# A change to a kernel

A Trainium2 kernel in raw Bass. Each change is traced through the code before it is run; then its result is given, and at the end why.

## The inputs

From the reference program:

~~~python
D_MODEL = 1024
BATCH = 1
SEQ = 512
DEPTH = 2
DEC_BATCH = 8
DEC_SEQ = 16
PAST_LEN = 1024
CHUNK = 64
N_MIXERS = 2
N_GLA_LAYERS = (DEPTH + 1) // 2
N_GDN_LAYERS = DEPTH // 2
DEEPNORM_ALPHA = (2.0 * DEPTH) ** 0.25
DEEPNORM_BETA = (8.0 * DEPTH) ** -0.25
LN_EPS = 1e-5
RMS_EPS = 1e-6
L2_EPS = 1e-6
FFN_RES = 0.5
GLA_HEADS = 4
GLA_DK = D_MODEL // 2 // GLA_HEADS
GLA_DV = D_MODEL // GLA_HEADS
GLA_GATE_RANK = 16
GLA_GATE_TAU = 16.0
GLA_QK_W = GLA_HEADS * GLA_DK
GLA_V_W = GLA_HEADS * GLA_DV
GLA_IN = 2 * GLA_QK_W + 2 * GLA_V_W
GDN_HEAD_DIM = 128
GDN_QK_HEADS = D_MODEL // GDN_HEAD_DIM
GDN_V_HEADS = 2 * GDN_QK_HEADS
GDN_KEY_W = GDN_QK_HEADS * GDN_HEAD_DIM
GDN_VAL_W = GDN_V_HEADS * GDN_HEAD_DIM
GDN_CONV = 4
GDN_CONV_DIM = 2 * GDN_KEY_W + GDN_VAL_W
GDN_IN = GDN_CONV_DIM + GDN_VAL_W + 2 * GDN_V_HEADS
D_FF = ((8 * D_MODEL // 3 + 127) // 128) * 128
kernel_name = 'hybrid_gla_gdn_macaron_stream_step'
~~~

The reference program's inputs, by name, type and shape:

~~~text
x_prompt: float32 [1, 512, 1024]
x_sample: float32 [8, 16, 1024]
state_gla: float32 [8, 1, 4, 128, 256]
state_gdn: float32 [8, 1, 16, 128, 128]
state_gdn_conv: float32 [8, 1, 3, 4096]
ln_g: float32 [2, 3, 1024]
ln_b: float32 [2, 3, 1024]
ffn1_w_gu: float32 [2, 1024, 5632]
ffn1_w_d: float32 [2, 2816, 1024]
ffn2_w_gu: float32 [2, 1024, 5632]
ffn2_w_d: float32 [2, 2816, 1024]
gla_w_in: float32 [1, 1024, 3072]
gla_w_a1: float32 [1, 1024, 16]
gla_w_a2: float32 [1, 16, 512]
gla_b_a: float32 [1, 512]
gla_norm_g: float32 [1, 256]
gla_w_o: float32 [1, 1024, 1024]
gdn_w_in: float32 [1, 1024, 6176]
gdn_conv_w: float32 [1, 4, 4096]
gdn_a_log: float32 [1, 16]
gdn_dt_bias: float32 [1, 16]
gdn_norm_g: float32 [1, 128]
gdn_w_o: float32 [1, 2048, 1024]
~~~

## The kernel

This version passes the check below. Parts that the changes do not touch are left out, as marked.

~~~python
from contextlib import ExitStack
import numpy as np
import concourse.bass as bass
from concourse import mybir
F32 = mybir.dt.float32
F32R = mybir.dt.float32r
U32 = mybir.dt.uint32
ALU = mybir.AluOpType
ACT = mybir.ActivationFunctionType
P = 128
D = 1024
KT = D // P
SEQ = 512
STREAMS, SLEN = 8, 16
TOK = SEQ + STREAMS * SLEN
TT = TOK // P
HALF = TOK // 2
# ... lines 18 to 39 left out
PLAN = [("ffn", 0), ("gla", 0), ("ffn", 1), ("ffn", 2), ("gdn", 0), ("ffn", 3)]
CH_FFN = 2 * FT + len(GROUPS) * KT
CH_GLA = GLA_HEADS * 6 + KT
CH_GDN = 2 * (GDN_KH // 2 * 6 + KT)
N_CHUNKS = sum({"ffn": CH_FFN, "gla": CH_GLA, "gdn": CH_GDN}[kind] for kind, _ in PLAN)
# ... lines 45 to 62 left out
    for at, n in ((C_L128, P), (C_L64, GLA_CHUNK), (C_L16, SLEN)):
# ... lines 64 to 80 left out
def build(nc, wstream, x_in, consts, ln_cols, w_a1, w_a2, b_a, norm_cols, w_ab, a_dt, conv_w, hist_in,
          gla_s, gdn_s, y_out, gla_p_out, gdn_p_out, hist_out, gla_s_out, gdn_s_out):
    with ExitStack() as ctx:
        def sb(name, shape, dt=F32):
            return ctx.enter_context(nc.sbuf_tensor(name, shape, dt))
        x = sb("x", [P, KT, TOK])
        xh = sb("xh", [P, KT, TOK], F32R)
        xl = sb("xl", [P, KT, TOK], F32R)
        hh = sb("hh", [P, 8, TOK], F32R)
        hl = sb("hl", [P, 8, TOK], F32R)
        raw = sb("raw", [P, 2, D])
# ... lines 92 to 103 left out
        work = sb("work", [P, 16384])
        gem = ctx.enter_context(nc.psum_tensor("gem", [P, 2, 2, 512], F32))
        msc = ctx.enter_context(nc.psum_tensor("msc", [P, 4, 512], F32))
        def view(at, *shape):
            n = int(np.prod(shape))
            v = work[:, at:at + n]
            if len(shape) == 1:
                return v
            names = "abcd"[:len(shape)]
            return v.rearrange(f"p ({' '.join(names)}) -> p {' '.join(names)}",
                               **{k: s for k, s in zip(names[1:], shape[1:])})
        def const(at, n=P):
            return cs[:, at:at + n]
        ident, ones = const(C_ID), const(C_ONES)
        ident_r, neg_r = cr[:, 0, :], (cr[:, 1, :], cr[:, 2, :])
        neg_in = view(16 * TOK, 2 * P)
        def over_tiles(m, n):
            return m.unsqueeze(1).broadcast_to([P, n, P])
        class Signal:
            def __init__(self, name, per=1, by=1, before=0):
                self.sem = ctx.enter_context(nc.semaphore(name))
                self.per, self.by = per, by
                self.before = before
            def at(self, step, j=0):
                return (number(step) * self.per + (j + 1 + self.before)) * self.by
        class Tile:
            def __init__(self, b, per, i, j):
                self.n = i * per + (b + j)
                self.half = i * (per // 2) + (b + j) // 2
        def tile(b, per, i, j):
            return b + per * i + j if isinstance(i, int) else Tile(b, per, i, j)
        def number(T):
            return T.n if isinstance(T, Tile) else T
        def half(T):
            return T // 2 if isinstance(T, int) else T.half
        loaded = [Signal("chunk_loaded_even", by=16), Signal("chunk_loaded_odd", by=16)]
        hi_ready = Signal("chunk_hi_ready")
        lo_ready = Signal("chunk_lo_ready")
# ... lines 142 to 160 stand in the diff
        N_IN = 4
        def tail_start(ph):
            n = PLAN.index(ph) + 1
            return (base[PLAN[n]] if n < len(PLAN) else N_CHUNKS) - KT
        def by_k(ap):
            return ap.rearrange("p (k n) -> p k n", k=KT)
        spare = {}
        for ph in PLAN:
            for e in range(2):
                cols = slice(HALF + e * P, HALF + (e + 1) * P)
                for c in (tail_start(ph) + 2 + e, tail_start(ph) + 6 + e):
                    spare[c] = (xh[:, :, cols], xl[:, :, cols])
                if ph != PLAN[0]:
                    top = slice(8 * TOK - (2 - e) * D, 8 * TOK - (1 - e) * D)
                    spare[base[ph] + 2 + e] = tuple(by_k(v[:].rearrange("p k n -> p (k n)")[:, top]) for v in (hh, hl))
        def hi_slot(c):
            return spare[c][0] if c in spare else by_k(wh[:, c % 2, :])
        def lo_slot(c):
            return spare[c][1] if c in spare else by_k(wl[:, c % 2, :])
        def pe_tile(pe, T, par, kts, rh, rl, before=None, k0=0):
            if T >= 2:
                pe.wait_ge(evacuated[par].sem, evacuated[par].at(half(T) - 1))
            pe.wait_ge(lo_ready.sem, lo_ready.at(T))
            for k in range(k0, kts):
                if before:
                    before(k)
                w_hi, w_lo = hi_slot(T)[:, k, :], lo_slot(T)[:, k, :]
                for n, (w, r) in enumerate(((w_hi, rh), (w_hi, rl), (w_lo, rh))):
                    for s in range(2):
                        mm = pe.matmul(gem[:, par, s, 0:HALF], w, r[:, k, s * HALF:(s + 1) * HALF],
                                       start=(k == 0 and n == 0), stop=(k == kts - 1 and n == 2))
            mm.then_inc(tile_done.sem, tile_done.by)
        def slot(par):
            return gem[:, par, :, 0:HALF]
        def halves(ap):
            return ap.rearrange("p (s n) -> p s n", s=2)
        def cast_chunk(act, c, after):
            act.wait_ge(loaded[c % 2].sem, loaded[c % 2].at(c // 2))
            act.wait_ge(tile_done.sem, tile_done.at(after))
            act.copy(hi_slot(c), by_k(raw[:, c % 2, :])).then_inc(hi_ready.sem, hi_ready.by)
        front_of = {base[ph] + j: j for ph in PLAN[1:] for j in range(4)}
        def act_split(act, T, par):
            if isinstance(T, int) and T in front_of:
                if front_of[T] < 2:
                    cast_chunk(act, T + 4, T)
                return
            nxt = half(T) + 1
            act.wait_ge(loaded[par].sem, loaded[par].at(nxt))
            if not (isinstance(T, int) and T < 0):
                act.wait_ge(tile_done.sem, tile_done.at(T))
            act.copy(wh[:, par, :], raw[:, par, :]).then_inc(hi_ready.sem, hi_ready.by)
        def loop(eng, n, body, peel=0):
            for i in range(peel):
                body(i)
            with eng.Fori(peel, n) as i:
                body(i)
# ... lines 217 to 228 stand in the diff
                    T = tile(first, 2, i, par)
                    pool.wait_ge(hi_ready.sem, hi_ready.at(T))
                    pool.tensor_tensor(wl[:, par, :], raw[:, par, :], wh[:, par, :].bitcast(F32),
                                              ALU.subtract)\
                       .then_inc(lo_ready.sem, lo_ready.by)
            loop(pool, (end - first) // 2, body)
        gate = view(0, TOK)
        hid = view(TOK, TOK)
        hid_hi = Signal("hidden_hi_ready")
        hid_lo = Signal("hidden_lo_ready")
        def ffn_parts(occ):
            b, f0 = base["ffn", occ], 0
            for g, n in enumerate(GROUPS):
                yield g, n, occ * FT + f0, b, b + 2 * n
                b += 2 * n + KT
                f0 += n
        def pe_ffn(pe, occ):
            for g, n, f0, b_up, b_down in ffn_parts(occ):
                def up(i):
                    if g == 0 and i == 0:
                        return pe_first_pair(pe, "ffn", occ)
                    for par in range(2):
                        pe_tile(pe, tile(b_up, 2, i, par), par, KT, xh, xl)
                in_line(n, up)
                def need(k):
                    if k == 0:
                        pe.wait_ge(hid_lo.sem, hid_lo.at(f0 + n - 2))
                    if k == n - 1:
                        pe.wait_ge(hid_lo.sem, hid_lo.at(f0 + n - 1))
                def down(i):
                    for par in range(2):
                        pe_tile(pe, tile(b_down, 2, i, par), par, n, hh, hl, before=need)
                if g < len(GROUPS) - 1:
                    in_line(KT // 2, down)
                else:
                    pe_tail(pe, ("ffn", occ), n, need)
        def act_ffn(act, occ):
            for g, n, f0, b_up, b_down in ffn_parts(occ):
                def up(i):
                    T = tile(b_up, 2, i, 0)
                    act.wait_ge(tile_done.sem, tile_done.at(T))
                    act_split(act, T, 0)
# ... lines 271 to 273 left out
                    act_split(act, tile(b_up, 2, i, 1), 1)
                loop(act, n, up, peel=0 if g else 2 if occ else 1)
                def down(i):
                    for par in range(2):
                        act_split(act, tile(b_down, 2, i, par), par)
# ... lines 279 to 282 left out
        def dve_ffn(dve, occ):
            for g, n, f0, b_up, b_down in ffn_parts(occ):
                def up(i):
                    T = tile(b_up, 2, i, 1)
                    dve.wait_ge(evacuated[0].sem, evacuated[0].at(half(T)))
                    dve.wait_ge(tile_done.sem, tile_done.at(T))
# ... lines 289 to 303 left out
        spread = view(5 * TOK, 2, HALF)
        centre = [view(10 * TOK, KT, HALF), view(6 * TOK, KT, HALF)]
        squares_ps = msc[:, 2:4, 0:HALF]
        LN_K = ((0, 1), (1, 2), (2, 4), (4, 6), (6, 8))
        LN_G = [g for g, (a, e) in enumerate(LN_K) for _ in range(a, e)]
        tail_half = Signal("tail_first_half_done", per=4)
        tail_evac = Signal("tail_first_half_evacuated", per=4)
        sum_ready = Signal("z_sum_ready", per=10)
        sqs_ready = Signal("z_square_sum_ready", per=10)
        sq_ready = Signal("z_square_ready", per=12)
        mean_mm = Signal("ln_mean_multiplied", per=2)
        stat_mm = Signal("ln_square_multiplied", per=2)
        mean_sq = Signal("ln_mean_squared", per=2)
        var_ready = Signal("ln_variance_ready", per=2)
        eps_ready = Signal("ln_variance_guarded", per=2)
        std_ready = Signal("ln_std_ready", per=2)
        rstd_ready = Signal("ln_rstd_ready", per=2)
        centred = Signal("ln_tiles_centred", per=2 * len(LN_K))
        normed = Signal("ln_tiles_normed", per=2 * len(LN_K))
        xh_ready = Signal("x_hi_ready", per=2 * KT)
        xl_ready = Signal("x_lo_ready", per=2 * KT)
        x_ready = [Signal("x_first_half_ready", per=KT), Signal("x_second_half_ready", per=KT)]
        def in_half(s):
            return slice(s * HALF, (s + 1) * HALF)
        def mean_bank(s):
            return msc[:, 2 * s, 0:HALF]
        def rstd_bank(s):
            return msc[:, 2 * s + 1, 0:HALF]
        def dve_down(dve, b_down, scale):
            def body(i):
                for par in range(2):
                    T = tile(b_down, 2, i, par)
                    xt = x[:, i * 2 + par, :]
                    dve.wait_ge(tile_done.sem, tile_done.at(T))
# ... lines 338 to 340 left out
        def pe_tail(pe, ph, kts, need):
            L, T0 = LN_OF[ph], tail_start(ph)
            early = ph[0] != "ffn"
            if early:
                pe_tile_parts(pe, T0 + 1, 1, range(EARLY), rh=hh, rl=hl)
            for m in range(4):
                pe_tile(pe, T0 + m, m % 2, kts, hh, hl, before=need, k0=EARLY if early and m < 2 else 0)
            for s in range(2):
                for j in range(4):
                    T = T0 + 4 + j
                    if s == 0:
                        pe.wait_ge(evacuated[j % 2].sem, evacuated[j % 2].at(half(T0 + 2 + j % 2)))
                        pe.wait_ge(lo_ready.sem, lo_ready.at(T))
                    else:
                        pe.wait_ge(tail_evac.sem, tail_evac.at(L, j))
                    for k in range(kts):
                        if s == 1 and j == 0 and k == 4:
                            pe_ln_sums(pe, ph, 0)
                        w_hi, w_lo = hi_slot(T)[:, k, :], lo_slot(T)[:, k, :]
                        for n, (w, r) in enumerate(((w_hi, hh), (w_hi, hl), (w_lo, hh))):
                            mm = pe.matmul(gem[:, j % 2, j // 2, 0:HALF], w, r[:, k, in_half(s)],
# ... lines 362 to 364 left out
                    else:
                        mm.then_inc(tile_done.sem, tile_done.by)
# ... lines 367 to 383 left out
        def act_tail(act, ph):
# ... lines 385 to 395 left out
            def square(s, j):
# ... lines 397 to 400 left out
                if j < 3:
                    act.wait_ge(sqs_ready.sem, sqs_ready.at(L, 3 + 3 * s + j))
                    out = msc[:, 2 + s, 0:HALF]
# ... lines 404 to 413 left out
            def hi(s, k):
# ... lines 415 to 417 left out
                act.activation(xh[:, k, in_half(s)], centre[s][:, k, :], ACT.Identity, scale=lnc[:, L, 0, k:k + 1],
# ... lines 419 to 464 left out
        def dve_tail(dve, ph, scale):
            L, T0 = LN_OF[ph], tail_start(ph)
            more = ph != PLAN[-1]
            for m in range(4):
                par, xt = m % 2, x[:, m, :]
                dve.wait_ge(tile_done.sem, tile_done.at(T0 + m))
# ... lines 471 to 484 left out
            def take(s, j):
# ... lines 486 to 488 left out
                else:
                    dve.wait_ge(tile_done.sem, tile_done.at(T0 + 4 + j))
                ins = dve.scalar_tensor_tensor(out=xt, in0=xt, scalar=scale, in1=gem[:, j % 2, j // 2, 0:HALF],
# ... lines 492 to 504 left out
            def add_square(s, j):
                dve.wait_ge(sq_ready.sem, sq_ready.at(L, 4 + 4 * s + j))
                dve.wait_ge(sqs_ready.sem, sqs_ready.at(L, 3 + 3 * s + j))
                dve.tensor_tensor(zsqs[:, in_half(s)], zsqs[:, in_half(s)], msc[:, 2 + s, 0:HALF], ALU.add)\
                   .then_inc(sqs_ready.sem, sqs_ready.by)
            def less_mean(s, g):
                a, e = LN_K[g]
                dve.wait_ge(mean_sq.sem, mean_sq.at(L, s))
                dve.scalar_tensor_tensor(out=centre[s][:, a:e, :],
                                         in0=mean_bank(s).unsqueeze(1).broadcast_to([P, e - a, HALF]), scalar=-1.0 / D,
# ... lines 515 to 528 left out
            def by_rstd(s, g):
# ... lines 530 to 532 left out
                dve.tensor_tensor(centre[s][:, a:e, :], centre[s][:, a:e, :],
                                  rstd_bank(s).unsqueeze(1).broadcast_to([P, e - a, HALF]), ALU.mult)\
# ... lines 535 to 566 left out
            less_mean(0, 4)
            by_rstd(0, 4)
            less_mean(1, 0)
            less_mean(1, 1)
            variance(1)
            less_mean(1, 2)
            inverse_root(1)
            by_rstd(1, 0)
            by_rstd(1, 1)
            full(0)
            full(1)
            by_rstd(1, 2)
            full(2)
            full(3)
            less_mean(1, 3)
            by_rstd(1, 3)
            full(4)
            full(5)
            less_mean(1, 4)
            by_rstd(1, 4)
            full(6)
            full(7)
        def pool_chunk(pool, c):
            pool.wait_ge(hi_ready.sem, hi_ready.at(c))
            pool.tensor_tensor(lo_slot(c), by_k(raw[:, c % 2, :]), hi_slot(c).bitcast(F32), ALU.subtract)\
                .then_inc(lo_ready.sem, lo_ready.by)
        def pool_ln(pool, ph, c):
            L = LN_OF[ph]
            def lo(s, ks):
                for k in ks:
                    pool.wait_ge(xh_ready.sem, xh_ready.at(L, s * KT + k))
                    pool.wait_ge(x_ready[s].sem, x_ready[s].at(L, k))
                    pool.tensor_tensor(xl[:, k, in_half(s)], x[:, k, in_half(s)], xh[:, k, in_half(s)].bitcast(F32),
                                       ALU.subtract).then_inc(xl_ready.sem, xl_ready.by)
            pool_chunk(pool, c)
            pool_chunk(pool, c + 1)
            lo(0, range(KT))
            pool_chunk(pool, c + 2)
# ... lines 605 to 611 stand in the diff
            return ap.rearrange("p (t n) -> p t n", t=TT)
        def col(t, n=P):
            return slice(t * n, (t + 1) * n)
        def bc(ap, n):
            return ap.unsqueeze(2).broadcast_to([P, ap.shape[1], n])
        def transposes(pe, out, src, signal):
            for t in range(TT):
                mm = pe.transpose(out[:, col(t)], src[:, col(t)], ident)
            mm.then_inc(signal.sem, signal.by)
        def pe_tile_parts(pe, T, par, parts, need=None, rh=xh, rl=xl):
            if parts[0] == 0:
                if T >= 2:
                    pe.wait_ge(evacuated[par].sem, evacuated[par].at(half(T) - 1))
                pe.wait_ge(lo_ready.sem, lo_ready.at(T))
            for k in parts:
                w_hi, w_lo = hi_slot(T)[:, k, :], lo_slot(T)[:, k, :]
                for n, (w, r) in enumerate(((w_hi, rh), (w_lo, rh), (w_hi, rl))):
                    if need and n != 1:
                        need(k, n // 2)
                    for s in range(2):
                        mm = pe.matmul(gem[:, par, s, 0:HALF], w, r[:, k, s * HALF:(s + 1) * HALF],
                                       start=(k == 0 and n == 0), stop=(k == KT - 1 and n == 2))
            if parts[-1] == KT - 1:
                mm.then_inc(tile_done.sem, tile_done.by)
        EARLY = KT - 2
        def early_products(pe, b_down, ready, last_step, a, e):
            if a == 0 < e:
                pe.wait_ge(ready.sem, ready.at(last_step - 1, 1))
            for n in range(a, e):
                m, k = n // EARLY, n % EARLY
                pe_tile_parts(pe, b_down + m, m, [k], rh=hh, rl=hl)
        def by_column_groups(pe, w):
            for s in range(2):
                for r in range(2):
                    for j in range(NROW):
                        mm = pe.matmul(msc[ROWS * j:ROWS * (j + 1), s, 0:HALF], w[:, NROW * r + j, :],
                                       x[:, NROW * r + j, s * HALF:(s + 1) * HALF], start=r == 0, stop=r == 1,
                                       skip_group_check=True)
            return mm
        def pe_first_pair(pe, kind, occ):
# ... lines 652 to 663 stand in the diff
                for n, w in enumerate((hi_slot(b + par), lo_slot(b + par))):
                    pe.matmul(gem[:, par, s, 0:HALF], w[:, k, :], xh[:, k, s * HALF:(s + 1) * HALF],
                              start=k == 0 and n == 0, stop=False)
            def lo_product(par, s, k):
                return pe.matmul(gem[:, par, s, 0:HALF], hi_slot(b + par)[:, k, :], xl[:, k, s * HALF:(s + 1) * HALF],
                                 start=False, stop=k == KT - 1)
            for s in range(2):
                for par in range(2):
                    pe.wait_ge(evacuated[par].sem, evacuated[par].at(half(b + par) - 2 + s))
                    pe.wait_ge(lo_ready.sem, lo_ready.at(b + par))
                both = KT if s == 0 else KT // 2
                for k in range(both):
                    pe.wait_ge(xh_ready.sem, xh_ready.at(L, s * KT + k))
                    hi_products(0, s, k)
                    hi_products(1, s, k)
                    if s == 0 and k == 2:
                        pe_ln_sums(pe, prev, 1)
                    if k >= 2:
                        pe.wait_ge(xl_ready.sem, xl_ready.at(L, s * KT + k - 2))
                        lo_product(0, s, k - 2)
                        lo_product(1, s, k - 2)
                for par in range(2):
                    for k in range(both, KT):
                        pe.wait_ge(xh_ready.sem, xh_ready.at(L, s * KT + k))
                        hi_products(par, s, k)
                    for k in range(both - 2, KT):
                        pe.wait_ge(xl_ready.sem, xl_ready.at(L, s * KT + k))
                        mm = lo_product(par, s, k)
                    if s == 1:
                        mm.then_inc(tile_done.sem, tile_done.by)
        def pe_projection(pe, b_down, ready, last_step, ph=None):
            def need(k):
                if k == 0:
                    pe.wait_ge(ready.sem, ready.at(last_step - 1, 1))
                if k == KT - 2:
                    pe.wait_ge(ready.sem, ready.at(last_step, 1))
            def down(i):
                for par in range(2):
                    pe_tile(pe, tile(b_down, 2, i, par), par, KT, hh, hl, before=need)
            if ph:
                pe_tail(pe, ph, KT, need)
            else:
                in_line(KT // 2, down)
        def act_projection(act, b_down):
            def down(i):
                for par in range(2):
                    act_split(act, tile(b_down, 2, i, par), par)
# ... lines 711 to 732 left out
        gla = {n: Signal("gla_" + n, per=p) for n, p in dict(
            rank_mm=1, rank=1, logit_mm=TT, logit_act=3 * TT, la=TT, zeroed=1,
# ... lines 735 to 737 left out
        a_pad = Signal("gla_params_padded")
        a_param = Signal("gla_params_loaded", by=16)
        a_sld = Signal("gla_state_loaded", by=16)
        a_sst = Signal("gla_state_stored", per=2, by=16)
# ... lines 742 to 746 left out
        def pe_gla(pe, occ):
            b = base["gla", 0]
            L = LN_OF["ffn", 0]
            def first(j):
                pe_tile_parts(pe, b + j, j % 2, range(KT))
# ... lines 752 to 758 left out
            for t in range(TT):
# ... lines 760 to 764 left out
                if t:
                    pe_tile_parts(pe, b + 2, 0, range(2 * t - 2, 2 * t))
            first(3)
            def body(i, last=False):
                h = i
                def parts(a, b):
                    if last:
# ... lines 772 to 774 left out
                    for n in range(a, min(b, 2 * KT) if last else b):
                        pe_tile_parts(pe, gla_tile(i, GLA_ORDER[n // KT]), n // KT % 2, [n % KT])
# ... lines 777 to 798 left out
                for n in range(NCK):
                    t, c = n // 2, n % 2
                    rows = slice(GLA_CHUNK * c, GLA_CHUNK * (c + 1))
# ... lines 802 to 826 left out
                for r in range(2):
                    for j in range(NROW):
                        two = slice(ROWS * j, ROWS * (j + 1))
# ... lines 830 to 836 left out
                for j in range(NROW):
                    two = slice(ROWS * j, ROWS * (j + 1))
# ... lines 839 to 842 left out
                pe.wait_ge(gla["on"].sem, gla["on"].at(h))
# ... lines 844 to 849 left out
            body(GLA_HEADS - 1, last=True)
# ... lines 851 to 853 left out
        def gla_loop(eng, body):
            with eng.Fori(0, GLA_HEADS - 1) as i:
                body(i)
            body(GLA_HEADS - 1, last=True)
        def act_gla(act, occ):
            b = base["gla", 0]
            def copy_in(T, par, j):
                act.wait_ge(tile_done.sem, tile_done.at(T))
                act.copy(halves(a_in[j]), slot(par)).then_inc(evacuated[par].sem, evacuated[par].by)
                act_split(act, T, par)
            copy_in(b, 0, 0)
            act.wait_ge(gla["rank_mm"].sem, gla["rank_mm"].at(0))
            act.copy(halves(a_rank), msc[:, 0:2, 0:HALF])\
# ... lines 867 to 880 left out
            def body(i, last=False):
                h = i
                def tile_out(n):
                    j, par = GLA_ORDER[n], n % 2
                    if last and j < 4:
                        return
                    T = gla_tile(i, j)
                    act.wait_ge(tile_done.sem, tile_done.at(T))
                    if j >= 4:
                        act.activation(halves(a_z[j - 4]), slot(par), ACT.Silu).then_inc(evacuated[par].sem, evacuated[par].by)
                    else:
                        act.copy(halves(a_in[j]), slot(par)).then_inc(evacuated[par].sem, evacuated[par].by)
                    act_split(act, T, par)
                act.dma_start(a_sin.rearrange("p s d n -> p s (d n)"), gla_s[h]).then_inc(a_sld.sem, a_sld.by)
                act.wait_ge(gla["v_mm"].sem, gla["v_mm"].at(h, 0))
                act.copy(a_vt[:, :, 0:P], tiles5(pair[1])).then_inc(gla["v"].sem, gla["v"].by)
                act.wait_ge(gla["v_mm"].sem, gla["v_mm"].at(h, 1))
                act.copy(a_vt[:, :, P:2 * P], tiles5(pair[0])).then_inc(gla["v"].sem, gla["v"].by)
# ... lines 899 to 905 left out
                act.copy(a_ket, tiles5(pair[0])).then_inc(gla["ke"].sem, gla["ke"].by)
                tile_out(1)
                root_table(act)
                for n in range(NCK):
                    if n % 2:
                        act.wait_ge(gla["o_mm"].sem, gla["o_mm"].at(h, n))
                        act.copy(a_o[:, n // 2, :], msc[:, (n // 2) % 2, 0:2 * P]).then_inc(gla["o"].sem, gla["o"].by)
# ... lines 913 to 916 left out
                act.copy(a_o[:, PT, :], msc[:, 0, 0:2 * P]).then_inc(gla["o"].sem, gla["o"].by)
# ... lines 918 to 932 left out
        def dve_gla(dve, occ):
            b = base["gla", 0]
            dve.wait_ge(x_ready[0].sem, x_ready[0].at(LN_OF["ffn", 0], KT - 1))
            dve.memset(a_att, 0.0).then_inc(gla["zeroed"].sem, gla["zeroed"].by)
# ... lines 937 to 941 left out
            def body(i, last=False):
# ... lines 943 to 965 left out
                dve.wait_ge(gla["zeroed"].sem, gla["zeroed"].at(0))
# ... lines 967 to 1007 left out
                dve.tensor_tensor(a_o, a_o, bc(a_std, 2 * P), ALU.mult).then_inc(gla["on"].sem, gla["on"].by)
# ... lines 1009 to 1020 left out
        def split_hidden(dve, src, slot_pair, d, step, S):
            to = slot_pair * 2 + d
            k = step * 2 + (d + (0 if S is gla else 2 * GLA_HEADS))
# ... lines 1024 to 1035 left out
        def gate_of(v, last):
            return d_in[v] if last else d_z[v]
# ... lines 1038 to 1086 left out
        gdn = {n: Signal("gdn_" + n, per=p) for n, p in dict(
# ... lines 1088 to 1094 left out
        d_sst = Signal("gdn_state_stored", per=2, by=16, before=1)
        gdn["og"].before = 2
        conv_step = Signal("conv_step", per=4)
# ... lines 1098 to 1106 left out
        QUADS = [slice(ROWS * q, ROWS * (q + 1)) for q in range(NROW)]
        def gdn_start(s_half):
            return base["gdn", 0] + 4 + s_half * (4 * 6 + KT)
        def gdn_tile(hf, i, n, last):
            return tile(gdn_start(hf), 6, i, n - 4 if last else n)
        def unit(v, t):
            return TT * v + t
        def units(v, n=TT):
            return slice(TT * v, TT * v + n)
# ... lines 1116 to 1119 left out
        def bank5(v, j, q=slice(0, P)):
            return msc[q, 2 * v + j, 0:TT * ROWS].rearrange("p (t n) -> p t n", t=TT)
        def bank4(v, j, q, at=0, n=ROWS):
            return msc[q, 2 * v + j, at:at + PT * n].rearrange("p (t n) -> p t n", t=PT)
        def pe_gdn(pe, occ):
            b = base["gdn", 0]
            L = LN_OF[PLAN[PLAN.index(("gdn", 0)) - 1]]
            def first(j):
                pe_tile_parts(pe, b + j, j % 2, range(KT))
# ... lines 1129 to 1135 left out
            pe_tile_parts(pe, b + 2, 0, range(0, 2))
# ... lines 1137 to 1140 left out
            pe_tile_parts(pe, b + 2, 0, range(2, KT))
            first(3)
# ... lines 1143 to 1154 left out
            def body(hf, i, last=False):
                s = i + 4 * hf
                def parts(a, b):
                    if not last:
                        for n in range(a, b):
                            pe_tile_parts(pe, gdn_tile(hf, i, n // KT, last), n // KT % 2, [n % KT])
                        return
                    a, b = GDN_LAST[a], GDN_LAST[b]
                    for n in range(a, min(b, 2 * KT)):
                        pe_tile_parts(pe, gdn_tile(hf, i, 4 + n // KT, last), n // KT, [n % KT])
# ... lines 1165 to 1238 left out
                lower, upper = slice(0, 2 * ROWS), slice(2 * ROWS, P)
# ... lines 1240 to 1262 left out
                ks, qs, tw, o = (msc[:, j, 0:2 * P] for j in range(4))
                for t in range(PT):
# ... lines 1265 to 1272 left out
                    pe.matmul(ks, d_kq[:, 0, col(t)], both, start=True, stop=True)
                    pe.matmul(qs, d_kq[:, 1, col(t)], both, start=True, stop=True)\
                      .then_inc(gdn["ks_mm"].sem, gdn["ks_mm"].by)
                    if t == 1:
# ... lines 1277 to 1279 left out
                        for a in range(2):
                            for r in range(2):
                                for j in range(NROW):
                                    two = slice(ROWS * j, ROWS * (j + 1))
# ... lines 1284 to 1302 left out
                    for v in range(2):
                        mm = pe.matmul(ks[:, col(v)], d_ke[:, v, :], d_vn[:, v, :], start=True, stop=True)
# ... lines 1305 to 1321 left out
                for v in range(2):
                    for j in range(NROW):
                        two = slice(ROWS * j, ROWS * (j + 1))
# ... lines 1325 to 1328 left out
                pe.wait_ge(gdn["on"].sem, gdn["on"].at(s))
# ... lines 1330 to 1339 left out
        def gdn_in_line(hf, body):
            for i in range(GDN_KH // 2):
                body(hf, i, last=hf == 1 and i == GDN_KH // 2 - 1)
        def act_gdn(act, occ):
            b = base["gdn", 0]
            def conv_in(T, par, tilenum, first):
                act.wait_ge(tile_done.sem, tile_done.at(T))
                if not first:
                    act.wait_ge(conv_done.sem, conv_done.at(tilenum - 1))
                act.copy(d_xp[:, HIST:HIST + HALF], gem[:, par, 0, 0:HALF])
                act.copy(d_xp[:, HIST + HALF:XS0], gem[:, par, 1, 0:SEQ - HALF])
                act.copy(d_xp[:, XS0:XPW].rearrange("p (s n) -> p s n", s=STREAMS)[:, :, HIST:],
                                gem[:, par, 1, SEQ - HALF:HALF].rearrange("p (s n) -> p s n", s=STREAMS))\
                   .then_inc(evacuated[par].sem, evacuated[par].by)
                act_split(act, T, par)
# ... lines 1355 to 1384 left out
            def body(hf, i, last=False):
                s = i + 4 * hf
                def conv_end(j):
                    if not last:
                        freed = (gdn["qk_mm"], s, j) if j < 2 else (gdn["v_mm"], s, j - 2)
                        conv_out(j, s * 4 + (4 + j), freed)
                def tile_out(j, split_done=False):
                    T = gdn_tile(hf, i, j, last)
                    if j < 4:
                        if not last:
                            conv_in(T, j % 2, s * 4 + (4 + j), False)
                        return
                    act.wait_ge(tile_done.sem, tile_done.at(T))
                    if not last:
                        act.wait_ge(gdn["att"].sem, gdn["att"].at(s, 1))
                    act.activation(halves(gate_of(j - 4, last)), slot(j % 2), ACT.Silu)\
                       .then_inc(evacuated[j % 2].sem, evacuated[j % 2].by)
                    if not split_done:
                        act_split(act, T, j % 2)
# ... lines 1404 to 1417 left out
                for j in range(2):
                    act.wait_ge(gdn["v_mm"].sem, gdn["v_mm"].at(s, j))
                    act.copy(d_vt[:, j], tiles5(pair[j])).then_inc(gdn["v"].sem, gdn["v"].by)
                for j in range(2):
                    act.wait_ge(gdn["kq_mm"].sem, gdn["kq_mm"].at(s, j))
                    act.copy(d_kq[:, 1 - j, :], pair[j]).then_inc(gdn["kq"].sem, gdn["kq"].by)
                act.wait_ge(gdn["qkm_mm"].sem, gdn["qkm_mm"].at(s))
                act.copy(d_qk, pair[1]).then_inc(gdn["qkm"].sem, gdn["qkm"].by)
# ... lines 1426 to 1431 left out
                tile_out(4 if last else 1)
# ... lines 1433 to 1435 left out
                for v in range(2):
                    act.wait_ge(gdn["t"].sem, gdn["t"].at(s, after(SMALL - 1, v)))
                    for q in QUADS[0:2]:
                        act.copy(t64[q, v, :, q], c_T[q, v, 0:PT, :])
                    for q in QUADS:
                        ins = act.copy(d_U[q, units(v), q], c_U[q, v, :, :])
# ... lines 1442 to 1482 left out
                if not last:
                    act_split(act, gdn_tile(hf, i, 4, last), 0)
# ... lines 1485 to 1496 left out
        def dve_gdn(dve, occ):
            b = base["gdn", 0]
            def conv(T, par, tilenum, head, j, first=False, taps=range(CONV)):
                if 0 in taps and not first:
# ... lines 1501 to 1531 left out
            conv(b, 0, 0, 0, 0, first=True)
            dve.wait_ge(gdn["ab_part"].sem, gdn["ab_part"].at(0))
            dve.tensor_copy(halves(d_ab), msc[:, 0:2, 0:HALF]).then_inc(gdn["ab"].sem, gdn["ab"].by)
# ... lines 1535 to 1566 left out
            def body(hf, i, last=False):
                s = i + 4 * hf
                def convolve(j, taps=range(CONV)):
                    if not last:
                        conv(gdn_tile(hf, i, j, last), j % 2, s * 4 + (4 + j), s + 1, j, taps=taps)
# ... lines 1572 to 1592 left out
                def small_mask(lv, q=slice(0, P)):
# ... lines 1594 to 1617 left out
                def cut(lv, v):
# ... lines 1619 to 1621 left out
                    elif lv == SMALL:
                        ins = dve.tensor_copy(c_P5[:, v], bank4(v, 0, slice(0, P)))
                    else:
                        q = slice(2 * ROWS, P)
# ... lines 1626 to 1629 left out
                def merge(lv, v):
# ... lines 1631 to 1638 left out
                    else:
                        q = slice(0, 2 * ROWS)
# ... lines 1641 to 1698 left out
                def gate_outputs(v):
                    dve.wait_ge(gdn["og_mm"].sem, gdn["og_mm"].at(s, v))
                    dve.wait_ge(evacuated[v].sem, evacuated[v].at(half(gdn_tile(hf, i, 4 + v, last))))
                    dve.scalar_tensor_tensor(out=d_og[v], in0=pair[v], scalar=nrm[:, 2:3], in1=gate_of(v, last),
# ... lines 1703 to 1716 left out
                        dve.wait_ge(gdn["s_zero"].sem, gdn["s_zero"].at(s))
                    else:
                        dve.wait_ge(gdn["state"].sem, gdn["state"].at(s, t - 1))
                    for v in range(2):
                        ins = dve.scalar_tensor_tensor(out=d_s[:, v, :], in0=d_s[:, v, :],
                                                       scalar=num("egl", t, v), in1=msc[:, 0, col(v)],
                                                       op0=ALU.mult, op1=ALU.add)
                    ins.then_inc(gdn["state"].sem, gdn["state"].by)
                    outputs(t)
                key_ends(PT)
                decay_stream(1)
                dve.wait_ge(gdn["vn"].sem, gdn["vn"].at(s, PT))
                spread_values()
                outputs(PT)
                dve.wait_ge(gdn["osq"].sem, gdn["osq"].at(s, NU - 1))
                dve.tensor_scalar(d_os, d_os, 1.0 / P, RMS_EPS, ALU.mult, ALU.add).then_inc(gdn["oss"].sem, gdn["oss"].by)
                dve.wait_ge(gdn["ostd"].sem, gdn["ostd"].at(s))
                dve.reciprocal(d_ors, d_ors).then_inc(gdn["ors"].sem, gdn["ors"].by)
                dve.wait_ge(gdn["ors"].sem, gdn["ors"].at(s))
                flat_o = d_o.rearrange("p t v n -> p (t v) n")
                dve.tensor_tensor(flat_o, flat_o, bc(d_ors, P), ALU.mult).then_inc(gdn["on"].sem, gdn["on"].by)
                new_stream(0)
                new_stream(1)
                for v in range(2):
                    gate_outputs(v)
                for v in range(2):
                    split_hidden(dve, d_og[v], i, v, s, gdn)
            for hf in range(2):
                gdn_in_line(hf, body)
                if hf == 0:
                    dve_down(dve, proj_start(hf), ALPHA)
                else:
                    dve_tail(dve, ("gdn", 0), 1.0)
        PE_OF = {"ffn": pe_ffn, "gla": pe_gla, "gdn": pe_gdn}
        ACT_OF = {"ffn": act_ffn, "gla": act_gla, "gdn": act_gdn}
        DVE_OF = {"ffn": dve_ffn, "gla": dve_gla, "gdn": dve_gdn}
        y_stored = Signal("y_stored", per=2 * KT, by=16)
        block = ctx.enter_context(nc.Block())
# ... lines 1755 to 1760 stand in the diff
                sp.dma_start(dst, src).then_inc(a_param.sem, a_param.by)
# ... lines 1762 to 1768 stand in the diff
                    sp.wait_ge(x_ready[s].sem, x_ready[s].at(LN_OF[PLAN[-1]], k))
                    sp.dma_start(y_out[:, k, cols], x[:, k, cols]).then_inc(y_stored.sem, y_stored.by)
            sp.wait_ge(conv_done.sem, conv_done.at(4 * GDN_KH - 1))
            sp.dma_start(hist_out, newh[:]).then_inc(hist_stored.sem, hist_stored.by)
            sp.wait_ge(y_stored.sem, y_stored.at(0, 2 * KT - 1))
            sp.wait_ge(hist_stored.sem, hist_stored.at(0))
            sp.wait_ge(d_sst.sem, d_sst.at(GDN_KH - 1, 1))
        @block.gpsimd
        def _(pool):
            done = 0
            for ph in PLAN:
                T0 = tail_start(ph)
                pool_supply(pool, done, T0 + 2)
                for c in range(T0 + 2, T0 + KT):
                    pool_chunk(pool, c)
                if ph != PLAN[-1]:
                    pool_ln(pool, ph, T0 + KT)
                    done = T0 + KT + 4
# ... lines 1787 to 1804 stand in the diff
               .then_inc(rounded.sem, rounded.by)
            for kind, occ in PLAN:
                DVE_OF[kind](dve, occ)
        @block.tensor
        def _(pe):
            for kind, occ in PLAN:
                PE_OF[kind](pe, occ)
            pe_ln_sums(pe, PLAN[-1], 1)
def chunk(w):
    k = w.shape[0] // P
    out = np.zeros((P, KT, P), w.dtype)
    out[:, :k] = w.reshape(k, P, P).transpose(1, 0, 2)
    return out.reshape(P, D)
def lay_weights(ins):
    out = np.zeros((N_CHUNKS, P, D), np.float32)
    n = 0
    def put(w, row, col, rows=D):
        nonlocal n
        out[n] = chunk(w[row:row + rows, col:col + P])
        n += 1
    def put_head(w, first, gates):
        for c in first:
            put(w, 0, c)
        for c in gates:
            put(w, 0, c)
    for kind, occ in PLAN:
        if kind == "ffn":
            name, layer = f"ffn{occ % 2 + 1}", occ // 2
            gu, dn, f0 = ins[name + "_w_gu"][layer], ins[name + "_w_d"][layer], 0
            for g in GROUPS:
                for f in range(f0, f0 + g):
                    put(gu, 0, f * P)
                    put(gu, 0, D_FF + f * P)
                for m in range(KT):
                    put(dn, f0 * P, m * P, g * P)
                f0 += g
        elif kind == "gla":
            w, wo = ins["gla_w_in"][0], ins["gla_w_o"][0]
            qkv = [(h * P, 512 + h * P, 1024 + 2 * h * P, 1024 + (2 * h + 1) * P) for h in range(GLA_HEADS)]
# ... lines 1844 to 1857 left out
    assert n == N_CHUNKS
# ... lines 1859 to 1861 left out
def kernel(**ins):
# ... lines 1863 to 1873 left out
    arrays = {
        "wstream": lay_weights(ins),
        "x_in": columns(tokens, KT).transpose(0, 2, 1),
# ... lines 1877 to 1909 left out
~~~

## The check

Each version is built for the chip and then run in the instruction-level simulator with its race detector on. The run must end, and the outputs must be finite and agree with the reference within bounds. A version can fail by a data race, a semaphore race, a deadlock, NaN or inf, wrong values, a read of memory that it has not written, or a refusal by the build. The simulator fills memory that was never written with NaN and refuses most reads of bytes that still belong to an earlier tile.

## Change 1, to the kernel above

~~~diff
--- before.py
+++ after.py
@@ -142,19 +142,24 @@
         tile_done = Signal("tile_done")
         evacuated = [Signal("even_tile_evacuated"), Signal("odd_tile_evacuated")]
         inputs_loaded = Signal("inputs_loaded", by=16)
-        start_split = Signal("start_split")
+        start_hi = [Signal("start_hi_even"), Signal("start_hi_odd")]
+        start_lo = Signal("start_lo")
         rounded = Signal("masks_rounded")
         base, first_tile = {}, 0
         for kind, occ in PLAN:
             base[kind, occ] = first_tile
             first_tile += {"ffn": CH_FFN, "gla": CH_GLA, "gdn": CH_GDN}[kind]
         LN_OF = {("ffn", 0): 0, ("gla", 0): 1, ("ffn", 1): 2, ("ffn", 2): 3, ("gdn", 0): 4, ("ffn", 3): 5}
-        x_loaded = [Signal("x_first_half_loaded", by=16), Signal("x_second_half_loaded", by=16)]
+        X_PIECES = ((0, 1), (1, 2), (2, 4), (4, 6), (6, 8))
+        x_loaded = [Signal(f"x_piece{n}_loaded", by=16) for n in range(len(X_PIECES))]
+        def x_piece(k):
+            return next(x_loaded[n] for n, (a, b) in enumerate(X_PIECES) if a <= k < b)
         def load_start(sp):
-            for h in range(2):
-                sp.dma_start(raw[:, h, :], wstream[h]).then_inc(loaded[h].sem, loaded[h].by)
-                ks = slice(h * KT // 2, (h + 1) * KT // 2)
-                sp.dma_start(x[:, ks, :], x_in[:, ks, :]).then_inc(x_loaded[h].sem, x_loaded[h].by)
+            sp.dma_start(raw[:, 0, :], wstream[0]).then_inc(loaded[0].sem, loaded[0].by)
+            for n, (a, b) in enumerate(X_PIECES):
+                sp.dma_start(x[:, a:b, :], x_in[:, a:b, :]).then_inc(x_loaded[n].sem, x_loaded[n].by)
+                if n == 1:
+                    sp.dma_start(raw[:, 1, :], wstream[1]).then_inc(loaded[1].sem, loaded[1].by)
             for dst, src in ((cs[:], consts[:, 0:N_CONST]), (neg_in, consts[:, N_CONST:N_LOADED]), (lnc[:], ln_cols),
                              (nrm[:], norm_cols)):
                 sp.dma_start(dst, src).then_inc(inputs_loaded.sem, inputs_loaded.by)
@@ -217,12 +222,14 @@
         def in_line(n, body):
             for i in range(n):
                 body(i)
-        def sp_supply(sp):
-            with sp.Fori(1, N_CHUNKS // 2) as i:
-                for par in range(2):
-                    T = tile(0, 2, i, par)
-                    sp.wait_ge(lo_ready.sem, lo_ready.at(T) - 2)
-                    sp.dma_start(raw[:, par, :], wstream[number(T)]).then_inc(loaded[par].sem, loaded[par].by)
+        def sp_chunk_pair(sp, i):
+            for par in range(2):
+                T = tile(0, 2, i, par)
+                sp.wait_ge(lo_ready.sem, lo_ready.at(T) - 2)
+                sp.dma_start(raw[:, par, :], wstream[number(T)]).then_inc(loaded[par].sem, loaded[par].by)
+        def sp_supply(sp, first):
+            with sp.Fori(first, N_CHUNKS // 2) as i:
+                sp_chunk_pair(sp, i)
         def pool_supply(pool, first, end):
             def body(i):
                 for par in range(2):
@@ -605,7 +612,6 @@
             lo(1, range(KT // 2))
             pool_chunk(pool, c + 3)
             lo(1, range(KT // 2, KT))
-        start_split.per = 2
         flat = msc[:].rearrange("p b n -> p (b n)")
         pair = [flat[:, 0:TOK], flat[:, 2 * 512:2 * 512 + TOK]]
         def tiles5(ap):
@@ -652,12 +658,31 @@
             ph, b = (kind, occ), base[kind, occ]
             if ph != PLAN[0]:
                 return pe_front(pe, PLAN[PLAN.index(ph) - 1], b)
-            def need(k, part):
-                pe.wait_ge(start_split.sem, start_split.at(k, part))
-            pe_tile_parts(pe, b, 0, range(KT // 2), need)
-            pe_tile_parts(pe, b + 1, 1, range(KT // 2))
-            pe_tile_parts(pe, b, 0, range(KT // 2, KT), need)
-            pe_tile_parts(pe, b + 1, 1, range(KT // 2, KT))
+            def products(T, w, r, k, last=False):
+                for s in range(2):
+                    mm = pe.matmul(gem[:, T, s, 0:HALF], w[:, k, :], r[:, k, s * HALF:(s + 1) * HALF],
+                                   start=k == 0 and w is hi_of[T] and r is xh, stop=last)
+                return mm
+            hi_of, lo_of = (hi_slot(0), hi_slot(1)), (lo_slot(0), lo_slot(1))
+            pe.wait_ge(a_pad.sem, a_pad.at(0))
+            idle = view(18 * TOK, P), view(18 * TOK + P, 512)
+            for _ in range(4):
+                pe.matmul(msc[:, 0, :], *idle, start=True, stop=True)
+            for ks in (range(KT // 2), range(KT // 2, KT)):
+                for T in range(2):
+                    pe.wait_ge(hi_ready.sem, hi_ready.at(T))
+                    for k in range(ks[0], ks[-1] + 2):
+                        if k in ks:
+                            pe.wait_ge(start_hi[k % 2].sem, start_hi[k % 2].at(k // 2))
+                            products(T, hi_of[T], xh, k)
+                        if k > ks[0]:
+                            pe.wait_ge(start_lo.sem, start_lo.at(k - 1))
+                            products(T, hi_of[T], xl, k - 1)
+                    pe.wait_ge(lo_ready.sem, lo_ready.at(T))
+                    for k in ks:
+                        mm = products(T, lo_of[T], xh, k, k == KT - 1)
+                    if ks[-1] == KT - 1:
+                        mm.then_inc(tile_done.sem, tile_done.by)
         def pe_front(pe, prev, b):
             L = LN_OF[prev]
             def hi_products(par, s, k):
@@ -1755,6 +1780,7 @@
         @block.sync
         def _(sp):
             load_start(sp)
+            sp_chunk_pair(sp, 1)
             sp.wait_ge(a_pad.sem, a_pad.at(0))
             copies = [(a_w2[ROWS * j:ROWS * j + RANK, :], w_a2) for j in range(NROW)]
             for dst, src in ((a_w1[:, :, 0:RANK], w_a1), *copies, (a_b[0:1, :], b_a)):
@@ -1762,7 +1788,7 @@
             for dst, src in ((d_wab, w_ab), (d_adt, a_dt.broadcast_to([P, 2, GDN_VH])),
                              (convw[:], conv_w), (hist[:], hist_in)):
                 sp.dma_start(dst, src).then_inc(d_param.sem, d_param.by)
-            sp_supply(sp)
+            sp_supply(sp, 2)
             for s in range(2):
                 cols = slice(s * HALF, (s + 1) * HALF)
                 for k in range(KT):
@@ -1787,18 +1813,23 @@
         @block.scalar
         def _(act):
             act_split(act, -2, 0)
-            act_split(act, -1, 1)
+            for k in range(1, KT, 2):
+                act.wait_ge(x_piece(k).sem, x_piece(k).at(0))
+                act.copy(xh[:, k, :], x[:, k, :]).then_inc(start_hi[1].sem, start_hi[1].by)
+                if k == 1:
+                    act_split(act, -1, 1)
             for kind, occ in PLAN:
                 ACT_OF[kind](act, occ)
         @block.vector
         def _(dve):
             dve.memset(view(18 * TOK, KT * ROWS + 512), 0.0).then_inc(a_pad.sem, a_pad.by)
             for k in range(KT):
-                dve.wait_ge(x_loaded[2 * k // KT].sem, x_loaded[2 * k // KT].at(0))
-                dve.tensor_copy(xh[:, k, :], x[:, k, :]).then_inc(start_split.sem, start_split.by)
-                dve.wait_ge(start_split.sem, start_split.at(k))
+                if k % 2 == 0:
+                    dve.wait_ge(x_piece(k).sem, x_piece(k).at(0))
+                    dve.tensor_copy(xh[:, k, :], x[:, k, :]).then_inc(start_hi[0].sem, start_hi[0].by)
+                dve.wait_ge(start_hi[k % 2].sem, start_hi[k % 2].at(k // 2))
                 dve.tensor_tensor(xl[:, k, :], x[:, k, :], xh[:, k, :].bitcast(F32), ALU.subtract)\
-                   .then_inc(start_split.sem, start_split.by)
+                   .then_inc(start_lo.sem, start_lo.by)
             dve.wait_ge(inputs_loaded.sem, 16 * N_IN)
             dve.tensor_copy(cr[:, 0, :], ident)
             dve.tensor_copy(cr[:, 1:3, :], neg_in.rearrange("p (a n) -> p a n", a=2))\
~~~

### Trace

1. The hunks in order.
   - Signals: `start_split` becomes `start_hi[0..1]` and `start_lo`; `x_loaded` grows from two to five, one per `X_PIECES` entry.
   - `load_start`: chunk 0, x pieces 0 and 1, chunk 1, x pieces 2 to 4, then the constants.
   - `sp_supply` gets `first`; its body becomes `sp_chunk_pair`.
   - `start_split.per` goes.
   - `pe_first_pair`: a new order of products into `gem[:, T, s]`, and four idle matmuls from `work` at `18 * TOK` into `msc[:, 0, :]`.
   - SP: chunks 2 and 3 are fetched before the parameter loads.
   - ACT: it makes the odd `xh` tiles. DVE: it makes the even `xh` tiles and every `xl` tile.

2. x pieces. (0,1),(1,2),(2,4),(4,6),(6,8) cover k = 0..7 once. `x_piece(3)` is piece 2 and `x_piece(7)` is piece 4. Each semaphore gets one DMA of +16 and is awaited at `.at(0)` = 16, so no partial count can pass.

3. The even and odd split. For k = 0, DVE waits on piece 0, copies, raises `start_hi[0]` to 1, waits for 1, subtracts and raises `start_lo` to 1. For k = 1, ACT waits on piece 1, copies and raises `start_hi[1]` to 1; DVE waits `start_hi[1].at(0)` = 1. DVE makes no x wait of its own at odd k. Does its read of `x[:, 1, :]` lack an order with the DMA? ACT waited for that DMA before the copy whose increment DVE awaits, so the chain closes it. At k = 3 the value is 2; at k = 7 it is 4. Each `start_hi` has one incrementing engine, and `start_lo` has DVE alone.

4. Can ACT stall? Its order is chunk 0 to `wh[:, 0]`, x tile 1, chunk 1 to `wh[:, 1]`, then x tiles 3, 5, 7. `act_split(act, -1, 1)` has `nxt` = -1 + 1 = 0 and waits only for `loaded[1]` at 16; T < 0 skips `tile_done`. Chunk 1 is issued in `load_start` after piece 1 without a wait. `hi_ready` still rises for chunk 0 and then chunk 1. No loop forms.

5. The fetch ahead. `sp_chunk_pair(sp, 1)` takes T = 2 and 3. The waits are `lo_ready.at(2) - 2` = 1 and `lo_ready.at(3) - 2` = 2. Value 1 means Pool has finished chunk 0, which needs `hi_ready` 1 and so ACT's read of `raw[:, 0]`; overwriting is safe. Pool's `pool_supply` needs no parameter. `loaded[0]` goes 16 to 32 only after its first 16 was consumed through ACT and Pool. The loop then starts at 2, so no chunk is repeated or dropped; the middle and last trips keep the former formula.

6. Products. First half, T = 0: the loop runs k = 0..4. k = 0 waits `start_hi[0]` at 1 and issues hi·xh with start. k = 1 issues hi·xh for 1 and hi·xl for 0 after `start_lo` 1. k = 4 is outside `ks` and issues only hi·xl for 3. Then `lo_ready` 1 and lo·xh for 0..3. T = 1 repeats this in its own two banks. Second half: k = 4..8, with hi·xl for 7 at k = 8, then lo·xh for 4..7 with `last` at 7. Each (T, s) has 24 products, one start, one stop. `w is hi_of[T]` compares stored tuple members, so identity holds, and `xh` is the same object. The start for T = 1 clears bits in other banks than T = 0.

7. `tile_done`. The increment for T = 0 sits on its last product, and T = 1's comes later, so the count of 1 then 2 keeps its meaning. ACT overwrites `wh[:, 0]` after `tile_done` 1, with all T = 0 products completed in order. DVE and ACT users of `gem` wait on the same counts. The removed `start_split` waits of PE are replaced by the `start_hi` and `start_lo` waits of step 6.

8. The idle matmuls. They write `msc[:, 0, :]`, 512 fp32, one whole bank, as the Trainium skill allows. The later PE writes to that bank follow in PE order, and readers await those later writes. Are the operand bytes written? DVE's memset covers `KT * ROWS + 512` columns from `18 * TOK` = 11520. The operands take 128 + 512 = 640 columns. With `KT` = 8 and 512 alone, 640 needs `ROWS` of at least 16; `RANK` columns fit in `ROWS`, and four row groups of 128 partitions make `ROWS` 32, giving 768. The `a_pad` wait orders the reads behind the memset, and the range ends at 12160, below 16384.

9. Who else writes those bytes? The memset increments `a_pad`, "gla_params_padded", and SP does `sp.wait_ge(a_pad.sem, a_pad.at(0))` before loading `a_w1[:, :, 0:RANK]`, `a_w2` and `a_b`. The definitions are left out. Yet the memset's width is `KT * ROWS`, the size of `a_w1` as `by_column_groups` indexes such a weight (8 tiles of `ROWS` columns), plus 512, the width of `GLA_QK_W` held by `a_w2`. The wait on `a_pad` has no other purpose than to place the DMAs behind the padding of the same bytes. The idle operands cover 640 of the 768 columns, so whichever of the two arrays comes first, both are touched.

10. Does anything order the PE reads before those DMA writes? PE: wait `a_pad` 1, four matmuls, no increment. SP: `load_start`, waits `lo_ready` 1 and 2, wait `a_pad` 1, DMA. The `lo_ready` counts come from Pool after ACT's `hi_ready`, after DMAs; none of these waits on PE. The first PE increment is `tile_done` at the end of step 6, and SP does not await it here. So a read of `view(18 * TOK, P)` and of the 512 columns after it is concurrent with the DMA into `a_w1` and `a_w2`. SP's early chunk waits will usually delay the DMA past the matmuls, but delay is not an order. The Trainium skill's overview states that engines run in parallel and synchronise only through semaphores.

11. Remaining places. The idle result is never used, so values do not suffer. Five net semaphores are added; the total stands in left-out lines and cannot be formed. DVE's later writes to x follow its own waits on all odd `start_hi`, so ACT's reads are covered.

12. Weighing: the split, the product order and the fetch ahead all close. The open fault is the idle matmuls' read of the padded parameter bytes against SP's parameter DMAs, both released by the same `a_pad` increment. The placement of `a_w1` and `a_w2` is inferred from widths and the wait, which leaves slight doubt. The forecast is a data race reported on `work` near column 11520.

Verdict before the run: it fails with a data race (chance of passing: 14 in 100).

### Result

The version failed with a data race.

~~~text
RaceCondition: Single-core race (core 0)
WRITE(work) without proper synchronization with prior op READ(work) which is PE instruction #4, but this WRITE is only synchronized with PE instructions through #0. The current op is SDMA packets on HWDGE queue of SP (qSPDynamicHW) engines 0,1,2,3,4,5,6,7,8,9,10,11,12,13,14,15 (#13 on engine 0).
Prior Instruction I-7699 :  PE Matmult out=[dt.float32@msc_set:[[2048, 128], [1, 512]]] in=[dt.float32@work_set+11648:[[16384, 128], [1, 512]], dt.float32@work_set+11520:[[16384, 128], [1, 128]]] start_tensor_calc=True stop_tensor_calc=True tile_size=(128, 128) tile_position=(0, 0) 
Current Instruction I-68 :  SP DMACopy wait:S[gla_params_padded]>=1 out=[dt.float32@work_set+11520:[[16384, 128], [32, 8], [1, 16]]] in=[dt.float32@w_a1_set:[[16, 1024], [1, 1], [1, 16]]] queue=qSPDynamicHW mode=Copy oob_is_err=True cce_op=AluOpType.bypass single_packet=False ant_dge_precooked=False  update:S[gla_params_loaded]+=16
~~~

## Trying a fix

Step 10 found this fault: the `WRITE(work)` is the `a_w1` DMA at 11520, behind only `gla_params_padded` 1, and the unordered read is PE instruction #4, an idle matmul on 11520 and 11648. Repair: the last idle matmul also increments `a_pad`, and SP awaits 2, covering `a_w2` too.

~~~diff
--- before.py
+++ after.py
@@ -668,5 +668,6 @@
             idle = view(18 * TOK, P), view(18 * TOK + P, 512)
             for _ in range(4):
-                pe.matmul(msc[:, 0, :], *idle, start=True, stop=True)
+                mm = pe.matmul(msc[:, 0, :], *idle, start=True, stop=True)
+            mm.then_inc(a_pad.sem, a_pad.by)
             for ks in (range(KT // 2), range(KT // 2, KT)):
                 for T in range(2):
@@ -1782,5 +1783,5 @@
             load_start(sp)
             sp_chunk_pair(sp, 1)
-            sp.wait_ge(a_pad.sem, a_pad.at(0))
+            sp.wait_ge(a_pad.sem, a_pad.at(1))
             copies = [(a_w2[ROWS * j:ROWS * j + RANK, :], w_a2) for j in range(NROW)]
             for dst, src in ((a_w1[:, :, 0:RANK], w_a1), *copies, (a_b[0:1, :], b_a)):
~~~

SP's wait for 2 counts DVE's memset and, after it, the last of PE's four in-order matmuls, so every parameter DMA follows all idle reads. PE's increment follows its own wait for 1, so that wait cannot be satisfied wrongly, and PE needs nothing from SP before it: no deadlock. No semaphore is added. What remains is a hidden fault in the new start order or another use of `a_pad` in a left-out line; both look unlikely. Chance of passing: 88 in 100.

The patched version passed the check.

The passing run confirms the order: SP's wait for 2 is met only after the last idle matmul, and PE stays in program order. The patch cures the fault and was not run on a chip. It gives up some overlap: the `d_param` loads, behind the same SP wait, now also follow the idle matmuls. The later chunk fetches followed them already: the first of these waits for `lo_ready` 3, which needs `hi_ready` 3 and so `tile_done` 1. Where `a_w2` lies is left out, so its overlap with the idle operands remains likely.

## Why change 1 failed

The rule, from the Trainium skill's overview: engines run in parallel and synchronise only through semaphores. A wait that two engines share orders each of them behind the signaller and neither against the other. Before the change the printed opening of `pe_first_pair` took no operand from `work`, so the one wait on `a_pad` was enough to place the parameter DMAs behind the padding.

On a chip the racing values reach only `msc[:, 0, :]`, which no printed line reads before a new start, and the DMA's data is unaffected: likely the checker alone objects (not run).

The trace in hindsight. Step 10 decided it. Its remark that SP "will usually delay the DMA past the matmuls" is a timing guess that no printed line settles.

Step 9 rested on left-out definitions of `a_w1` and `a_w2`. The message settles `a_w1` at column 11520 and `ROWS` as 32, which gives the memset 8 × 32 + 512 = 768 columns, as step 8 supposed. The overlap with the `a_w2` load stays likely, since the message names only the `a_w1` DMA.

The patched version passed with the split, the product order and the fetch ahead in place, in agreement with steps 3 to 7.

To carry over. When a new instruction reads a buffer, list every other engine's or DMA's write of those bytes: a write that waits only for the signal that the read also waits for is not ordered after the read.
